# A change to a kernel

A Trainium2 kernel in Tile for eight cores. Each change is traced through the code before it is run; then its result is given, and at the end why.

## The inputs

From the reference program:

~~~python
D_MODEL = 2048
BATCH = 1
SEQ = 256
DEPTH = 1
CHUNK = 64
N_META = 16
ATT_HEADS = 16
ATT_HEAD_DIM = 128
ATT_WIDTH = ATT_HEADS * ATT_HEAD_DIM
CONV_WIDTH = D_MODEL
CONV_GROUPS = 16
CONV_K = 3
Q_BLOCK = 128
EPS = 1e-6
_IN_SIZES = (ATT_WIDTH, ATT_WIDTH, ATT_WIDTH, ATT_HEADS, ATT_WIDTH,
             CONV_WIDTH, CONV_WIDTH, CONV_WIDTH, CONV_WIDTH, D_MODEL, D_MODEL)
N_IN = 4 * ATT_WIDTH + ATT_HEADS + 4 * CONV_WIDTH + 2 * D_MODEL
kernel_name = "fox_shortconv_gated_hybrid_block"
_drawn_inputs = setup_float32
def setup_float32(seed: int = 0) -> dict:
    key = jax.random.key(0)
    ks = jax.random.split(key, 11)
    f32 = jnp.float32
    x = jax.random.normal(ks[0], (BATCH, SEQ, D_MODEL), f32)
    meta_tokens = jax.random.normal(ks[1], (N_META, D_MODEL), f32)
    norm_gain = 1.0 + 0.01 * jax.random.normal(ks[2], (DEPTH, D_MODEL), f32)
    w_in = jax.random.normal(ks[3], (DEPTH, D_MODEL, N_IN), f32) * D_MODEL ** -0.5
    b_f = (jnp.linspace(1.0, 6.0, ATT_HEADS, dtype=f32)[None, :]
           + 0.1 * jax.random.normal(ks[4], (DEPTH, ATT_HEADS), f32))
    conv_w = jax.random.normal(ks[5], (DEPTH, CONV_K, CONV_WIDTH), f32) * CONV_K ** -0.5
    w_att_o = jax.random.normal(ks[6], (DEPTH, ATT_WIDTH, D_MODEL), f32) * ATT_WIDTH ** -0.5
    w_conv_o = jax.random.normal(ks[7], (DEPTH, CONV_WIDTH, D_MODEL), f32) * CONV_WIDTH ** -0.5
    w_out = jax.random.normal(ks[8], (DEPTH, D_MODEL, D_MODEL), f32) * D_MODEL ** -0.5
    final_gain = 1.0 + 0.01 * jax.random.normal(ks[9], (D_MODEL,), f32)
    return {"x": x, "meta_tokens": meta_tokens, "norm_gain": norm_gain, "w_in": w_in,
            "b_f": b_f, "conv_w": conv_w, "w_att_o": w_att_o, "w_conv_o": w_conv_o,
            "w_out": w_out, "final_gain": final_gain}
def setup_float32(seed=0):
    import zlib
    import numpy as np
    out = dict(_drawn_inputs(seed))
    spreads = {}
    factors = {}
    for name, (base, spread) in spreads.items():
        noise = np.random.default_rng([zlib.crc32(name.encode()), seed]).standard_normal(out[name].shape)
        drawn = base * np.exp(spread * noise) if base else spread * noise
        out[name] = __import__('jax').numpy.asarray(drawn.astype(out[name].dtype))
    for name, factor in factors.items():
        out[name] = (out[name] * factor).astype(out[name].dtype)
    return out
def setup_inputs():
    return {k: jnp.asarray(v).astype(jnp.bfloat16) for k, v in setup_float32(0).items()}
~~~

## The kernel

This version passes the check below.

~~~python
import concourse.bass as bass
from concourse import mybir
from concourse.replica_groups import get_cc_xor_peer_info
from concourse.masks import make_causal_mask, make_identity
AF = mybir.ActivationFunctionType
ALU = mybir.AluOpType
BF = mybir.dt.bfloat16
F32 = mybir.dt.float32
AX = mybir.AxisListType
D = 2048
KB = 16
NM = 16
L = 256
T = NM + L
EPS = 1e-6
OFF = dict(q=0, k=2048, v=4096, f=6144, z=6160, u=8208, gb=10256, gc=12304, zc=14352, ma=16400, mc=18448)
def input_shard_spec():
    r8 = ("core_a", "core_b", "hbm")
    return {
        "b_f": (None, r8),
        "conv_w": (None, None, r8),
        "w_att_o": (None, None, r8),
        "w_conv_o": (None, None, r8),
    }
def kernel(tc, ins, outs):
    nc = tc.nc
    out = outs[0]
    with (
        tc.sbuf_pool(name="const", bufs=1) as cp,
        tc.sbuf_pool(name="wts", bufs=1) as wp,
        tc.sbuf_pool(name="act", bufs=1) as ap_,
        tc.sbuf_pool(name="tmp", bufs=2) as tp,
        tc.tile_pool(name="dram", bufs=1, space=bass.MemoryType.DRAM) as dp,
        tc.psum_pool(name="psp", bufs=4) as psp,
        tc.psum_pool(name="psa", bufs=2) as psa,
        tc.psum_pool(name="pst", bufs=2) as pst,
    ):
        with tc.manual_schedule():
            _body(tc, nc, ins, out, cp, wp, ap_, tp, dp, psp, psa, pst)
def _body(tc, nc, ins, out, cp, wp, ap_, tp, dp, psp, psa, pst):
    ALL = [list(range(8))]
    PIECES = [(0, 128), (128, 64), (192, 64)]
    TOK = [(0, NM), (NM, 128), (NM + 128, 128)]
    x = ins["x"]
    xr = ap_.tile([128, 2, D], BF, name="xr")
    mr = ap_.tile([128, 2, 128], BF, name="mr")
    gc_rows = cp.tile([16, 128], BF, name="gc_rows")
    def load_x(eng, c):
        s = bass.ts(c, 512)
        eng.dma_start(out=xr[:, :, s], in_=x[0, :, s].rearrange("(t p) d -> p t d", p=128))
    load_x(nc.sync, 0)
    pid = nc.sync.partition_id()
    nc.scalar.dma_start(out=gc_rows[:], in_=ins["norm_gain"][0].rearrange("(a b) -> a b", b=128))
    load_x(nc.scalar, 1)
    nc.scalar.preload_act_table_set("natural_log_exp_and_others")
    warm = cp.tile([128, 512], BF, name="warm", tag="sqjB")
    nc.vector.memset(warm[:], 0.0)
    wps = psa.tile([128, 512], F32, name="att")
    for i in range(5):
        nc.tensor.matmul(wps[:], lhsT=warm[:, 0:128], rhs=warm[:], start=True, stop=True)
    ident = cp.tile([128, 128], BF, name="ident")
    make_identity(nc, ident[:])
    bfb = cp.tile([128, 2], BF, name="bfb")
    fgb = cp.tile([128, 128], BF, name="fgb")
    fgw = cp.tile([128, 256], BF, name="fgw")
    cw_cols = cp.tile([128, 6], BF, name="cw_cols")
    vs = [None] + [ap_.tile([128, 256], BF, name=f"v{i}") for i in (1, 2)]
    vmeta = ap_.tile([128, 4, 128], BF, name="vmeta")
    nc.gpsimd.memset(vmeta[:], 0.0)
    pmeta = ap_.tile([128, 4, 32], BF, name="pmeta")
    nc.gpsimd.memset(pmeta[:], 0.0)
    mm = cp.tile([128, T], BF, name="mm")
    nc.vector.memset(mm[:, 0 : NM + 128], 0.0)
    make_causal_mask(nc, mm[:, NM + 128 : T], mask_val=-1e30)
    bm = [cp.tile([128, T + NM + 128], F32, name=f"bm{h}") for h in range(2)]
    onesr = cp.tile([2, T], F32, name="onesr")
    nc.vector.memset(onesr[:], 1.0)
    msx = cp.tile([128, 3], F32, name="msx")
    nc.vector.memset(msx[:], 1.0)
    ssx = cp.tile([128, 2, 4], F32, name="ssx")
    ssr = cp.tile([128, 2], F32, name="ssr")
    mhalf = cp.tile([128, 3], F32, name="mhalf")
    nc.vector.memset(mhalf[:], -0.5)
    epst = cp.tile([128, 1], F32, name="epst")
    nc.vector.memset(epst[:], EPS)
    fl = cp.tile([128, 3, 2], F32, name="fl")
    nc.vector.memset(fl[:], 0.0)
    nlp = cp.tile([128, 3, 128], BF, name="nlp")
    nc.vector.memset(nlp[:], 0.0)
    cb = cp.tile([128, T], BF, name="cb")
    nc.vector.memset(cb[:], 0.0)
    identf = cp.tile([128, 128], F32, name="identf")
    nc.vector.tensor_copy(out=identf[:], in_=ident[:])
    selv = cp.tile([128, 2], F32, name="selv")
    nc.vector.tensor_tensor(out=selv[:], in0=ident[:, 0:2], in1=ident[:, 32:34], op=ALU.add)
    nc.vector.tensor_tensor(out=selv[:], in0=selv[:], in1=ident[:, 64:66], op=ALU.add)
    sel = [cp.tile([128, 128], BF, name=f"sel{h}") for h in range(2)]
    for h in range(2):
        nc.vector.tensor_copy(out=sel[h][:], in_=selv[:, h : h + 1].to_broadcast([128, 128]))
    mself = cp.tile([128, NM], F32, name="mself")
    nc.vector.tensor_reduce(out=mself[:], in_=identf[:].rearrange("p (k t) -> p t k", k=8), op=ALU.add, axis=AX.X)
    msel = cp.tile([128, 8, NM], BF, name="msel")
    nc.vector.tensor_copy(out=msel[:], in_=mself[:].unsqueeze(1).to_broadcast([128, 8, NM]))
    onesb = cp.tile([128, 128], BF, name="onesb")
    nc.vector.memset(onesb[:], 1.0)
    W = {}
    win = ins["w_in"][0].rearrange("(k p) n -> p k n", p=128)
    issued = []
    def wdma(out_, in_):
        d = nc.sync.dma_start(out=out_, in_=in_)
        if len(issued) >= 3:
            tc.add_manual_dep(d.ins, issued[-3].ins.name, mybir.DependencyInfo(mybir.DependencyClass.Sync, mybir.DependencyReason.DATA), reason="weight stream depth")
        issued.append(d)
    def wtile(key, h):
        if key not in W:
            n = 258 if key == "v" else 256
            W[key] = [wp.tile([128, 8, n], BF, name=f"w_{key}{i}") for i in range(2)]
        return W[key][h]
    def load_w(key, h):
        t = wtile(key, h)
        wdma(t[:, :, 0:256], win[:, 8 * h : 8 * h + 8, bass.ds(pid * 256 + OFF[key], 256)])
        if key == "v":
            with nc.allow_non_contiguous_dma(reason="two forget columns"):
                wdma(t[:, :, 256:258], win[:, 8 * h : 8 * h + 8, bass.ds(pid * 2 + OFF["f"], 2)])
    def load_o(key, src):
        v = src[0].rearrange("(k p) n -> p k n", p=128)
        for h in range(2):
            wdma(wtile(key, h)[:], v[:, 8 * h : 8 * h + 8, :])
    def load_4(key, c):
        es = bass.ds(4 * (c % 2), 4)
        return nc.sync.dma_start(out=wtile(key, c // 2)[:, es, :], in_=win[:, bass.ts(c, 4), bass.ds(pid * 256 + OFF[key], 256)])
    for c in range(4):
        load_4("q", c)
        if c < 2:
            load_x(nc.sync, c + 2)
    for h in range(2):
        nc.sync.dma_start(out=mr[:, h, :], in_=ins["meta_tokens"][:, bass.ts(h, 1024)].rearrange("t (k c) -> k t c", k=8))
    for c in range(4):
        issued.append(load_4("k", c))
    for key in ("u", "gc", "v", "z", "gb", "zc", "ma", "mc"):
        for h in range(2):
            load_w(key, h)
        if key == "gc":
            with nc.allow_non_contiguous_dma(reason="six taps a channel"):
                nc.sync.dma_start(out=cw_cols[:], in_=ins["conv_w"][0].rearrange("j (a p) -> p (j a)", p=128))
        if key == "v":
            nc.sync.dma_start(out=bfb[:], in_=ins["b_f"][0:1, :].to_broadcast([128, 2]))
    for h in range(2):
        nc.sync.dma_start(out=fgw[:, bass.ts(h, 128)], in_=ins["final_gain"][bass.ds(pid * 128 + 1024 * h, 128)].unsqueeze(0).to_broadcast([128, 128]))
        nc.sync.dma_start(out=fgb[64 * h : 64 * h + 64, :], in_=ins["final_gain"][bass.ds(pid * 128 + 1024 * h, 128)].unsqueeze(0).to_broadcast([64, 128]))
    load_o("co", ins["w_conv_o"])
    load_o("ao", ins["w_att_o"])
    vo = ins["w_out"][0].rearrange("(k p) n -> p k n", p=128)
    def load_wo(h, g, after=None):
        wdma(wtile("wo", h)[:, :, bass.ts(g, 128)], vo[:, 8 * h : 8 * h + 8, bass.ds(pid * 128 + 1024 * g, 128)])
        if after is not None:
            tc.add_manual_dep(issued[-1].ins, after.ins.name, mybir.DependencyInfo(mybir.DependencyClass.Sync, mybir.DependencyReason.DATA), reason="exchange first")
    xres0 = ap_.tile([128, 2, 128], BF, name="xres0")
    xres1 = ap_.tile([128, 2, 128], BF, name="xres1")
    for g in range(2):
        nc.sync.dma_start(out=xres0[:, g, :], in_=x[0, 0:128, bass.ds(pid * 128 + 1024 * g, 128)])
        nc.sync.dma_start(out=xres1[:, g, :], in_=x[0, 128:256, bass.ds(pid * 128 + 1024 * g, 128)])
    def wk(key, kb):
        return W[key][kb // 8][:, kb % 8, :]
    gps = pst.tile([128, 16], BF, name="tr")
    nc.tensor.transpose(gps[:], gc_rows[:], ident[0:16, 0:16])
    gv = cp.tile([128, 16], F32, name="gv")
    nc.vector.tensor_copy(out=gv[:], in_=gps[:])
    hT = ap_.tile([128, KB, T], BF, name="hT")
    def meta_t():
        ps = psa.tile([128, 2, 128], BF, name="att")
        for h in range(2):
            nc.tensor.transpose(ps[:, h, :], mr[:, h, :], ident[:])
        for h in range(2):
            ks = bass.ts(h, 8)
            nc.vector.tensor_tensor(out=hT[:, ks, 0:NM], in0=ps[:, h, :].rearrange("p (k t) -> p k t", k=8), in1=gv[:, ks].unsqueeze(2).to_broadcast([128, 8, NM]), op=ALU.mult)
    def x_t(kp):
        pool, nm_ = (psp, "proj") if kp < 2 else (pst, "tr")
        ps = pool.tile([128, 2, L], BF, name=nm_)
        for e in range(2):
            c = bass.ts(2 * kp + e, 128)
            nc.tensor.transpose(ps[:, e, 0:128], xr[:, 0, c], ident[:])
            nc.tensor.transpose(ps[:, e, 128:L], xr[:, 1, c], ident[:])
        if kp % 2 == 0:
            nc.vector.tensor_tensor(out=hT[:, 2 * kp : 2 * kp + 2, NM:T], in0=ps[:], in1=gv[:, 2 * kp : 2 * kp + 2].unsqueeze(2).to_broadcast([128, 2, L]), op=ALU.mult)
        else:
            for e in range(2):
                kb = 2 * kp + e
                if kb == 15:
                    nc.vector.tensor_scalar(out=hT[:, kb, NM:T], in0=ps[:, e, :], scalar1=gv[:, kb : kb + 1], scalar2=None, op0=ALU.mult)
                else:
                    nc.scalar.activation(hT[:, kb, NM:T], ps[:, e, :], AF.Copy, scale=gv[:, kb : kb + 1])
    def proj(key, j, lo, n, within=None, at=8):
        ps = psp.tile([128, n], F32, name="proj")
        for kb in range(KB):
            if kb == at and within is not None:
                within()
            nc.tensor.matmul(ps[:], lhsT=wk(key, kb)[:, bass.ts(j, 128)], rhs=hT[:, kb, lo : lo + n], start=(kb == 0), stop=(kb == KB - 1))
        return ps
    def own(n, nm, bufs):
        return tp.tile([128, n], F32, name=nm, tag=nm, bufs=bufs)
    def f32t(n, nm):
        return tp.tile([128, n], F32, name=nm, tag="f32t", bufs=8)
    qk = [("q", 0, NM, L), ("q", 1, NM, L), ("k", 0, 0, T), ("k", 1, 0, T)]
    qkp = {}
    def qk_part(i, lo_, hi_):
        key, j, lo, n = qk[i]
        if i not in qkp:
            qkp[i] = psp.tile([128, n], F32, name="proj")
        ps = qkp[i]
        for kb in range(lo_, hi_):
            nc.tensor.matmul(ps[:], lhsT=wk(key, kb)[:, bass.ts(j, 128)], rhs=hT[:, kb, lo : lo + n], start=(kb == 0), stop=(kb == KB - 1))
    def q_pair(kb):
        for i in range(2):
            qk_part(i, kb, kb + 2)
    junk_t = [cp.tile([128, 512], BF, name="sqjA"), cp.tile([128, 256], BF, name="sqjC"), cp.tile([128, 512], BF, name="sqjB")]
    def x_sq(row, c):
        xs = xr[:, row, bass.ts(c, 512)]
        if row == 0:
            nc.scalar.activation(junk_t[0][:], xs, AF.Square, accum_out=ssx[:, 0, c : c + 1])
        else:
            nc.vector.scalar_tensor_tensor(out=junk_t[2][:], in0=xs, scalar=1.0, in1=xs, op0=ALU.mult, op1=ALU.mult, accum_out=ssx[:, 1, c : c + 1])
    for kp in range(4):
        x_t(kp)
    x_sq(0, 0)
    x_sq(1, 0)
    x_sq(1, 1)
    for c in range(4):
        q_pair(4 * c)
        if c == 3:
            meta_t()
        q_pair(4 * c + 2)
        if c < 2:
            x_t(2 * c + 4)
            x_t(2 * c + 5)
            x_sq(0, c + 1)
            x_sq(1, c + 2)
            if c == 1:
                x_sq(0, 3)
    ssp = cp.tile([128, 1], F32, name="ssp")
    mrf = mr[:].rearrange("p h c -> p (h c)")
    nc.vector.scalar_tensor_tensor(out=junk_t[1][:], in0=mrf, scalar=1.0, in1=mrf, op0=ALU.mult, op1=ALU.mult, accum_out=ssp[:])
    qk_part(2, 0, 4)
    sph = cp.tile([128, 2], BF, name="sph")
    nc.vector.tensor_copy(out=sph[:, 0:1], in_=ssp[:])
    nc.vector.tensor_tensor(out=sph[:, 1:2], in0=ssp[:], in1=sph[:, 0:1], op=ALU.subtract)
    qk_part(3, 0, 2)
    mps = psa.tile([128, 1], F32, name="att")
    for e in range(2):
        nc.tensor.matmul(mps[:], lhsT=msel[:].rearrange("p k t -> p (k t)"), rhs=sph[:, e : e + 1], start=(e == 0), stop=(e == 1))
    qk_part(3, 2, 4)
    for i in (2, 3):
        qk_part(i, 4, 8)
    bps = psa.tile([128, T], F32, name="att")
    qk_part(2, 8, 16)
    dgh, dgl = {}, {}
    nc.vector.tensor_reduce(out=ssr[:], in_=ssx[:], op=ALU.add, axis=AX.X)
    nc.vector.tensor_scalar(out=msx[:, 1:3], in0=ssr[:], scalar1=1.0 / D, scalar2=EPS, op0=ALU.mult, op1=ALU.add)
    nc.vector.tensor_scalar(out=msx[0:NM, 0:1], in0=mps[0:NM, :], scalar1=1.0 / D, scalar2=EPS, op0=ALU.mult, op1=ALU.add)
    rsx = cp.tile([128, 3], F32, name="rsx")
    nc.gpsimd.tensor_tensor(out=rsx[:], in0=msx[:], in1=mhalf[:], op=ALU.pow)
    rs = {i: rsx[0 : TOK[i][1], i : i + 1] for i in range(3)}
    for i in (0, 1, 2):
        n = TOK[i][1]
        dgh[i] = cp.tile([128, n], BF, name=f"dgh{i}")
        nc.vector.tensor_scalar(out=dgh[i][:], in0=ident[:, 0:n], scalar1=rsx[:, i : i + 1], scalar2=None, op0=ALU.mult)
    for i in (0, 1, 2):
        n = TOK[i][1]
        dgl[i] = cp.tile([128, n], BF, name=f"dgl{i}")
        nc.vector.scalar_tensor_tensor(out=dgl[i][:], in0=ident[:, 0:n], scalar=rsx[:, i : i + 1], in1=dgh[i][:], op0=ALU.mult, op1=ALU.subtract)
    for b in range(3):
        o_, n_ = TOK[b]
        nc.tensor.matmul(bps[:, o_ : o_ + n_], lhsT=onesb[:], rhs=dgh[b][:], start=True, stop=False)
        nc.tensor.matmul(bps[:, o_ : o_ + n_], lhsT=onesb[:], rhs=dgl[b][:], start=False, stop=True)
    qk_part(3, 8, 16)
    rsb = cp.tile([128, T], F32, name="rsb")
    nc.vector.tensor_copy(out=rsb[:], in_=bps[:])
    qT = ap_.tile([128, 2, L], BF, name="qT")
    kT = ap_.tile([128, 2, T], BF, name="kT")
    for j in range(2):
        nc.vector.scalar_tensor_tensor(out=qT[:, j, :], in0=qkp[j][:], scalar=128.0 ** -0.5, in1=rsb[:, NM:T], op0=ALU.mult, op1=ALU.mult)
    for j in range(2):
        nc.vector.tensor_tensor(out=kT[:, j, :], in0=qkp[2 + j][:], in1=rsb[:], op=ALU.mult)
    rsb2 = cp.tile([128, T], F32, name="rsb2")
    nc.vector.tensor_tensor(out=rsb2[:], in0=rsb[:], in1=rsb[:], op=ALU.mult)
    t1s = {}
    def conv_u(j):
        pu = proj("u", j, NM - 2, L + 2)
        t1s[j] = own(L + 2, "t1", 2)
        nc.vector.tensor_tensor(out=t1s[j][:], in0=pu[:], in1=rsb2[:, NM - 2 : T], op=ALU.mult)
    conv_u(0)
    conv_u(1)
    def v_forget():
        for i in (0, 1, 2):
            o_, n = TOK[i]
            ps = psp.tile([128, 258], F32, name="proj")
            if i == 0:
                for kk in range(4):
                    for g in range(4):
                        kb = 4 * g + kk
                        nc.tensor.matmul(ps[32 * g : 32 * g + NM, :], lhsT=hT[:, kb, 0:NM], rhs=wk("v", kb), start=(kk == 0), stop=(kk == 3))
                src = tp.tile([NM, 258], F32, name="vm", tag="f32t", bufs=8)
                nc.vector.tensor_copy(out=src[:], in_=ps[0:NM, :])
                for g in range(1, 4):
                    nxt = tp.tile([NM, 258], F32, name="vm", tag="f32t", bufs=8)
                    nc.vector.tensor_tensor(out=nxt[:], in0=ps[32 * g : 32 * g + NM, :], in1=src[:], op=ALU.add)
                    src = nxt
            else:
                for kb in range(KB):
                    nc.tensor.matmul(ps[:], lhsT=hT[:, kb, o_ : o_ + n], rhs=wk("v", kb), start=(kb == 0), stop=(kb == KB - 1))
                src = ps
            nc.vector.scalar_tensor_tensor(out=fl[0:n, i, :], in0=src[:, 256:258], scalar=rs[i], in1=bfb[0:n, :], op0=ALU.mult, op1=ALU.add)
            if i == 0:
                vm = src
            else:
                nc.scalar.activation(vs[i][0:n, :], src[:, 0:256], AF.Copy, scale=rs[i])
        ab = cp.tile([128, 6], F32, name="ab")
        flf = fl[:].rearrange("p a b -> p (a b)")
        nc.vector.scalar_tensor_tensor(out=ab[:], in0=flf, scalar=-1.0, in1=flf, op0=ALU.mult, op1=ALU.min)
        ex = cp.tile([128, 6], F32, name="ex")
        nc.scalar.activation(ex[:], ab[:], AF.Exp)
        lnv = cp.tile([128, 6], F32, name="lnv")
        nc.scalar.activation(lnv[:], ex[:], AF.Ln, bias=1.0)
        for r in range(4):
            nc.scalar.activation(vmeta[32 * r : 32 * r + NM, r, :], vm[:, bass.ts(r // 2, 128)], AF.Copy, scale=rs[0])
        mx = cp.tile([128, 6], F32, name="mx")
        nc.vector.tensor_scalar(out=mx[:], in0=flf, scalar1=-1.0, scalar2=0.0, op0=ALU.mult, op1=ALU.max)
        nl = cp.tile([128, 3, 2], F32, name="nl")
        nc.vector.tensor_tensor(out=nl[:].rearrange("p a b -> p (a b)"), in0=mx[:], in1=lnv[:], op=ALU.add)
        for lo, hi, n in ((0, 1, NM), (1, 3, 128)):
            nc.vector.tensor_copy(out=nlp[0:n, lo:hi, 0:2], in_=nl[0:n, lo:hi, :])
            nc.vector.tensor_tensor(out=nlp[0:n, lo:hi, 32:34], in0=nl[0:n, lo:hi, :], in1=nlp[0:n, lo:hi, 0:2], op=ALU.subtract)
    a_mine = ap_.tile([128, 2, L], BF, name="a_mine")
    c_mine = ap_.tile([128, 2, L], BF, name="c_mine")
    a_all = ap_.tile([128, 8, 2, L], BF, name="a_all", tag="xr")
    c_all = ap_.tile([128, 8, 2, L], BF, name="c_all")
    m_mine = [ap_.tile([128, 2, n], BF, name=f"m_mine{i}") for i, (_, n) in enumerate(PIECES)]
    m_all = [wp.tile([128, 8, 2, n], BF, name=f"m_all{i}", tag=f"w_{('k0', 'k1', 'v0')[i]}") for i, (_, n) in enumerate(PIECES)]
    o_all = [ap_.tile([128, 8, 65 + i // 2], F32, name=f"o_all{i}") for i in range(4)]
    o_mine = [t[:, 0, :] for t in o_all]
    for i in range(4):
        nc.gpsimd.memset(o_all[i][:, 1:8, :], 0.0)
    with tc.collective(
        replica_groups=ALL,
        shared_outs=[a_all[:], c_all[:]] + [t[:] for t in m_all] + [t[:, 1:8, :] for t in o_all],
        sems=8,
    ) as cc:
        def gather(slot, every, mine, pat):
            inc = cc.remote_dma_broadcast_einops(every, mine, remote_sem=cc.sems[slot], repeat=pat)
            cc.wait_inc(cc.sems[slot], inc, acquire=[every])
        cwv = cp.tile([128, 6], F32, name="cwv")
        nc.vector.tensor_copy(out=cwv[:], in_=cw_cols[:])
        acc4 = {}
        cus = {}
        def conv_cu(j, pg):
            cu = f32t(L + 2, "cu")
            nc.vector.tensor_tensor(out=cu[:], in0=pg[:], in1=t1s[j][:], op=ALU.mult)
            cus[j] = cu
        def conv_taps(j):
            cu = cus[j]
            cw = [cwv[:, 2 * i + j : 2 * i + j + 1] for i in range(3)]
            a1 = f32t(L, "a1")
            nc.scalar.activation(a1[:], cu[:, 0:L], AF.Copy, scale=cw[0])
            a2 = f32t(L, "a2")
            nc.vector.scalar_tensor_tensor(out=a2[:], in0=cu[:, 1 : L + 1], scalar=cw[1], in1=a1[:], op0=ALU.mult, op1=ALU.add)
            a3 = f32t(L, "a3")
            nc.vector.scalar_tensor_tensor(out=a3[:], in0=cu[:, 2 : L + 2], scalar=cw[2], in1=a2[:], op0=ALU.mult, op1=ALU.add)
            acc4[j] = own(L, "a4", 2)
            nc.gpsimd.tensor_tensor(out=acc4[j][:], in0=a3[:], in1=rsb[:, NM:T], op=ALU.mult)
        bias, sps, pns, sbs, nms, pes, sms = {}, {}, {}, {}, {}, {}, {}
        def att_cum():
            cum = pst.tile([128, T], F32, name="tr")
            for i in range(3):
                o_, n = TOK[i]
                nc.tensor.matmul(cum[:, o_ : o_ + n], lhsT=nlp[:, i, :], rhs=ident[:, 0:n], start=True, stop=True)
            c0 = tp.tile([2, T], F32, name="c0", tag="f32t", bufs=8)
            nc.vector.tensor_copy(out=c0[:], in_=cum[32:34, :])
            c1 = tp.tile([2, T], F32, name="c1", tag="f32t", bufs=8)
            cr = tp.tile([2, T], F32, name="cr", tag="f32t", bufs=8)
            nc.vector.tensor_tensor(out=cr[:], in0=cum[0:2, :], in1=c0[:], op=ALU.add)
            nc.vector.tensor_tensor_scan(out=c1[:], data0=onesr[:], data1=cr[:], initial=0.0, op0=ALU.mult, op1=ALU.add)
            nc.vector.tensor_copy(out=cb[0:2, :], in_=c1[:])
            c2 = tp.tile([2, T], F32, name="c2", tag="f32t", bufs=8)
            nc.vector.tensor_tensor(out=c2[:], in0=c1[:], in1=cb[0:2, :], op=ALU.subtract)
            nc.vector.tensor_copy(out=cb[32:34, :], in_=c2[:])
            nc.vector.tensor_tensor(out=cb[64:66, :], in0=c2[:], in1=cb[32:34, :], op=ALU.subtract)
        bcs = {}
        def att_bias():
            for h in range(2):
                bcs[h] = pst.tile([128, T], F32, name="tr")
                nc.tensor.matmul(bcs[h][:], lhsT=sel[h][:], rhs=cb[:], start=True, stop=True)
        def att_bias_mask(h):
            nc.vector.tensor_tensor(out=bm[h][:, 0 : NM + 128], in0=bcs[h][:, 0 : NM + 128], in1=mm[:, 128:T], op=ALU.add)
            nc.vector.tensor_tensor(out=bm[h][:, NM + 128 :], in0=bcs[h][:], in1=mm[:], op=ALU.add)
        def att_s(h, qt):
            kn = NM + 128 * (qt + 1)
            s = psa.tile([128, T], F32, name="att")
            nc.tensor.matmul(s[:, 0:kn], lhsT=qT[:, h, bass.ts(qt, 128)], rhs=kT[:, h, 0:kn], start=True, stop=True)
            sps[h, qt] = s
        def att_sm1(h, qt):
            kn = NM + 128 * (qt + 1)
            s = sps[h, qt]
            nm = tp.tile([128, 1], F32, name="nm")
            lo = 0 if qt == 0 else NM + 128
            t = tp.tile([128, T], F32, name="t")
            nc.vector.tensor_tensor_reduce(out=t[:, 0:kn], in0=s[:, 0:kn], in1=bm[h][:, lo : lo + kn], scale=-1.0, scalar=3.0e38, op0=ALU.add, op1=ALU.min, accum_out=nm[:])
            p = tp.tile([128, T], BF, name="p")
            sm = tp.tile([128, 1], F32, name="sm")
            nc.scalar.activation(p[:, 0:kn], t[:, 0:kn], AF.Exp, bias=nm[:], scale=-1.0, accum_out=sm[:])
            pes[h, qt], sms[h, qt] = p, sm
        def att_sm2(h, qt):
            kn = NM + 128 * (qt + 1)
            ri = tp.tile([128, 1], F32, name="ri")
            nc.vector.reciprocal(out=ri[:], in_=sms[h, qt][:])
            pn = ap_.tile([128, T], BF, name=f"pn{h}{qt}")
            nc.vector.tensor_scalar(out=pn[:, NM:kn], in0=pes[h, qt][:, NM:kn], scalar1=ri[:], scalar2=None, op0=ALU.mult)
            nc.vector.tensor_scalar(out=pmeta[:, 2 * h + qt, 0:NM], in0=pes[h, qt][:, 0:NM], scalar1=ri[:], scalar2=None, op0=ALU.mult)
            pns[h, qt] = pn
        pTs, adone = {}, {}
        def att_t(h, qt):
            nk = qt + 1
            tps = pst.tile([128, 2, 128], BF, name="tr")
            for i in range(nk):
                nc.tensor.transpose(tps[:, i, :], pns[h, qt][:, TOK[i + 1][0] : TOK[i + 1][0] + 128], ident[:])
            pT = tp.tile([128, 2, 128], BF, name="pT", bufs=4)
            nc.vector.tensor_copy(out=pT[:, 0:nk, :], in_=tps[:, 0:nk, :])
            pTs[h, qt] = pT
        def att_tm():
            tps = psa.tile([128, 128], BF, name="att")
            nc.tensor.transpose(tps[:], pmeta[:].rearrange("p r c -> p (r c)"), ident[:])
            pT = ap_.tile([128, 128], BF, name="pTm")
            nc.vector.tensor_copy(out=pT[:], in_=tps[:])
            pTs["meta"] = pT
        def att_pv(h, gz):
            ops = psa.tile([128, 256], F32, name="att")
            for qt in range(2):
                for i in range(1, qt + 2):
                    nc.tensor.matmul(ops[:, bass.ts(qt, 128)], lhsT=vs[i][:, bass.ts(h, 128)], rhs=pTs[h, qt][:, i - 1, :], start=(i == 1), stop=False)
                nc.tensor.matmul(ops[:, bass.ts(qt, 128)], lhsT=vmeta[:, 2 * h + qt, :], rhs=pTs["meta"][:], start=False, stop=True)
            adone[h] = nc.vector.tensor_tensor(out=a_mine[:, h, :], in0=ops[:], in1=gz[:], op=ALU.mult)
        def evac_z(ps):
            zs = own(L, "zs", 4)
            nc.vector.tensor_tensor(out=zs[:], in0=ps[:], in1=rsb[:, NM:T], op=ALU.mult)
            return zs
        def silu(zs):
            sg = f32t(L, "sg")
            nc.scalar.activation(sg[:], zs[:], AF.Sigmoid)
            gz = own(L, "gz", 2)
            nc.vector.tensor_tensor(out=gz[:], in0=zs[:], in1=sg[:], op=ALU.mult)
            return gz
        def conv_out(j, pb):
            o5 = own(L, "o5", 2)
            nc.vector.tensor_tensor(out=o5[:], in0=pb[:], in1=acc4[j][:], op=ALU.mult)
            return o5
        for j in range(2):
            conv_cu(j, proj("gc", j, NM - 2, L + 2))
            conv_taps(j)
        v_forget()
        zs0 = evac_z(proj("z", 0, NM, L))
        zs1 = evac_z(proj("z", 1, NM, L, att_cum, 2))
        pb0 = proj("gb", 0, NM, L)
        att_bias()
        for h in range(2):
            att_bias_mask(h)
        o5 = [conv_out(0, pb0)]
        for qt in range(2):
            att_s(0, qt)
        for qt in range(2):
            att_sm1(0, qt)
        pb1 = proj("gb", 1, NM, L)
        for qt in range(2):
            att_sm2(0, qt)
        o5.append(conv_out(1, pb1))
        for qt in range(2):
            att_s(1, qt)
        for qt in range(2):
            att_sm1(1, qt)
        pzc0 = proj("zc", 0, NM, L)
        for qt in range(2):
            att_sm2(1, qt)
        zsc0 = evac_z(pzc0)
        for qt in range(2):
            att_t(0, qt)
        pzc1 = proj("zc", 1, NM, L, att_tm)
        gz0 = silu(zs0)
        cdone = []
        def c_out(j, gz):
            cdone.append(nc.vector.tensor_tensor(out=c_mine[:, j, :], in0=o5[j][:], in1=gz[:], op=ALU.mult))
        gzc = silu(zsc0)
        c_out(0, gzc)
        for qt in range(2):
            att_t(1, qt)
        gz1 = silu(zs1)
        att_pv(0, gz0)
        c_out(1, silu(evac_z(pzc1)))
        gather(1, c_all[:], c_mine[:], "R p j t -> S p R j t")
        sgm = {}
        sg_all = cp.tile([128, 4, L], F32, name="sg_all", tag="sqjA")
        for key in ("ma", "mc"):
            for j in range(2):
                ps = proj(key, j, NM, L)
                if (key, j) == ("ma", 0):
                    att_pv(1, gz1)
                    gather(0, a_all[:], a_mine[:], "R p j t -> S p R j t")
                zs = evac_z(ps)
                sg = sg_all[:, 2 * (key == "mc") + j, :]
                nc.scalar.activation(sg, zs[:], AF.Sigmoid)
                sgm[key, j] = sg
                if (key, j) == ("ma", 0):
                    load_wo(0, 0, adone[1])
                    load_wo(1, 0)
                    load_wo(0, 1)
        nc.scalar.preload_act_table_set("sqrt_and_others")
        def branch(key, every, j, o_, n):
            ps = psp.tile([128, n], F32, name="proj")
            for kb in range(KB):
                nc.tensor.matmul(ps[:], lhsT=wk(key, kb)[:, bass.ts(j, 128)], rhs=every[:, kb // 2, kb % 2, o_ : o_ + n], start=(kb == 0), stop=(kb == KB - 1))
            return ps
        mdone = {}
        def merge(i):
            o_, n = PIECES[i]
            ycs = []
            for j in range(2):
                yc = branch("co", c_all, j, o_, n)
                y1 = tp.tile([128, n], F32, name="y1", tag="y1", bufs=4)
                nc.vector.tensor_tensor(out=y1[:], in0=yc[:], in1=sgm["mc", j][:, o_ : o_ + n], op=ALU.mult)
                ycs.append(y1)
            for j in range(2):
                ya = branch("ao", a_all, j, o_, n)
                y2 = tp.tile([128, n], F32, name="y2", tag="y2")
                nc.vector.tensor_tensor(out=y2[:], in0=ya[:], in1=sgm["ma", j][:, o_ : o_ + n], op=ALU.mult)
                mdone[i] = nc.vector.tensor_tensor(out=m_mine[i][:, j, :], in0=ycs[j][:], in1=y2[:], op=ALU.add)
            gather(2 + i, m_all[i][:], m_mine[i][:], "R p j t -> S p R j t")
        def outp_mm(i):
            if i == 0:
                ps = []
                for g in range(2):
                    pg = psp.tile([128, 128], F32, name="proj")
                    nc.tensor.matmul(pg[:], lhsT=ident[:], rhs=xres0[:, g, :], start=True, stop=False)
                    for kb in range(KB):
                        nc.tensor.matmul(pg[:], lhsT=m_all[0][:, kb // 2, kb % 2, :], rhs=wk("wo", kb)[:, bass.ts(g, 128)], start=False, stop=(kb == KB - 1))
                    ps.append(pg)
            else:
                ps = psp.tile([128, 128], F32, name="proj")
                for g in range(2):
                    nc.tensor.matmul(ps[64 * g : 64 * g + 64, :], lhsT=ident[:, bass.ts(i - 1, 64)], rhs=xres1[:, g, :], start=True, stop=False)
                for kb in range(KB):
                    for g in range(2):
                        nc.tensor.matmul(ps[64 * g : 64 * g + 64, :], lhsT=m_all[i][:, kb // 2, kb % 2, :], rhs=wk("wo", kb)[:, bass.ts(g, 128)], start=False, stop=(kb == KB - 1))
            return ps
        def outp_evac(i, ps):
            for g in range(2 if i == 0 else 1):
                pg = ps[g] if i == 0 else ps
                gain = fgw[:, bass.ts(g, 128)] if i == 0 else fgb[:]
                o = o_mine[g if i == 0 else i + 1]
                junk = tp.tile([128, 128], F32, name="rj", tag="rj")
                nc.scalar.activation(junk[:], pg[:], AF.Square, scale=D ** -0.5, accum_out=o[:, 64:65])
                nc.vector.tensor_tensor(out=o[:, 0:64].bitcast(BF), in0=pg[:], in1=gain, op=ALU.mult)
                if i:
                    nc.scalar.activation(o[64:128, 65:66], o[0:64, 64:65], AF.Copy)
                    nc.vector.tensor_copy(out=o[0:64, 65:66], in_=o[64:128, 64:65])
        def outp(i):
            outp_evac(i, outp_mm(i))
        OSEM = (5, 5, 6, 7)
        def send_out(which):
            for arm in tc.SwitchCoreId([mybir.EngineType.Pool]):
                rank = arm.logical % 8
                base = arm.logical - rank
                total = 0
                for r in range(1, 8):
                    total += bin(get_cc_xor_peer_info(base + r, r, node_id_4=arm.node_id_4).peer_dma_mask).count("1")
                for i in which:
                    if rank:
                        to = get_cc_xor_peer_info(arm.logical, rank, node_id_4=arm.node_id_4)
                        cc.remote_dma(o_all[i][:, rank, :], o_mine[i], remote_sem=cc.sems[OSEM[i]], pid=to.peer_pid, routing_id=to.peer_routing_id, dma_engine_mask=to.peer_dma_mask)
                if not rank:
                    for sem in sorted({OSEM[i] for i in which}):
                        share = [i for i in which if OSEM[i] == sem]
                        cc.wait_inc(cc.sems[sem], total * len(share), acquire=[o_all[i][:, 1:8, :] for i in share])
        fos, rfs, fsq = {}, {}, {}
        def norm_s(i):
            st = tp.tile([128, 1], F32, name="st")
            sj = tp.tile([128, 8], F32, name=f"sj{i}")
            a, b = (o_all[0][:, :, 64], o_all[1][:, :, 64]) if i == 0 else (o_all[i + 1][:, :, 64], o_all[i + 1][:, :, 65])
            nc.vector.tensor_tensor_reduce(out=sj[:], in0=a, in1=b, scale=1.0, scalar=0.0, op0=ALU.add, op1=ALU.add, accum_out=st[:])
            fsq[i] = tp.tile([128, 1], F32, name=f"fsq{i}")
            nc.scalar.activation(fsq[i][:], st[:], AF.Sqrt, bias=epst[:])
        def norm_r(i):
            rfs[i] = tp.tile([128, 1], F32, name=f"rf{i}")
            nc.vector.reciprocal(out=rfs[i][:], in_=fsq[i][:])
        def norm_f(i, h, lo, n, eng):
            if i not in fos:
                fos[i] = ap_.tile([128, 2048 if i == 0 else 1024], BF, name=f"fo{i}", **(dict(tag="xr") if i == 0 else {}))
            src = o_all[h if i == 0 else i + 1][:, lo : lo + n, 0:64].bitcast(BF)
            base = 1024 * h + 128 * lo
            fo3 = fos[i][:, base : base + 128 * n].rearrange("p (r c) -> p r c", c=128)
            if eng is nc.vector:
                nc.vector.tensor_scalar(out=fo3, in0=src, scalar1=rfs[i][:], scalar2=None, op0=ALU.mult)
            else:
                nc.scalar.activation(fo3, src, AF.Copy, scale=rfs[i][:])
        def store(i, h, lo, n):
            o_, t = PIECES[i]
            base = 1024 * h + 128 * lo
            if i == 0:
                dst = out[0, 0:128, base : base + 128 * n]
            else:
                dst = out[0, o_ : o_ + t, :].rearrange("t (h c) -> h t c", h=2)[:, :, base : base + 128 * n]
            nc.sync.dma_start(out=dst, in_=fos[i][:, base : base + 128 * n])
        merge(0)
        load_wo(1, 1, mdone[0])
        merge(1)
        merge(2)
        outp(0)
        send_out((0, 1))
        outp(1)
        ps2 = outp_mm(2)
        norm_s(0)
        norm_r(0)
        outp_evac(2, ps2)
        send_out((2, 3))
        norm_f(0, 0, 0, 6, nc.vector)
        norm_f(0, 0, 6, 2, nc.scalar)
        store(0, 0, 0, 8)
        norm_f(0, 1, 0, 2, nc.scalar)
        norm_s(1)
        norm_f(0, 1, 2, 6, nc.vector)
        store(0, 1, 0, 8)
        norm_r(1)
        norm_f(1, 0, 6, 2, nc.scalar)
        norm_f(1, 0, 0, 6, nc.vector)
        store(1, 0, 0, 8)
        norm_s(2)
        norm_r(2)
        norm_f(2, 0, 0, 6, nc.vector)
        store(2, 0, 0, 6)
        norm_f(2, 0, 6, 2, nc.vector)
        store(2, 0, 6, 2)
~~~

## The check

Each version is built for the chip and then run in the instruction-level simulator with its race detector on. The run must end, and the outputs must be finite and agree with the reference within bounds. A version can fail by a data race, a semaphore race, a deadlock, NaN or inf, wrong values, a read of memory that it has not written, or a refusal by the build. The simulator fills memory that was never written with NaN and refuses most reads of bytes that still belong to an earlier tile. Tile gives a tile its slot at its first write; tiles of one tag take their slots in the order in which the code first writes them, while other ready work may be reordered; a deadlock over slots is found when the kernel is built. The race detector takes semaphore waits and drains, with what follows from them, as order. Queue order serves between TensorE's matmuls and transposes, except in the row-tile case below; on another engine it does not order a compute instruction's write after an earlier compute instruction's read, whatever the distance. It also counts as data races, when nothing orders them, two engines on one PSUM bank and 32-partition quadrant, reads included; two matmuls from different row tiles of one tiling mode into one bank and quadrant; and two Pool instructions in which different Q7 cores both read or both write the same 16 partitions, the cores being counted from each operand's start partition. A wait on an engine's compute instruction covers its earlier compute instructions. Most reads of SBUF or PSUM bytes last written under another tensor's name are refused, padding included.

## Change 1, to the kernel above

~~~diff
--- before.py
+++ after.py
@@ -343,7 +343,7 @@
     with tc.collective(
         replica_groups=ALL,
         shared_outs=[a_all[:], c_all[:]] + [t[:] for t in m_all] + [t[:, 1:8, :] for t in o_all],
-        sems=8,
+        sems=5,
     ) as cc:
         def gather(slot, every, mine, pat):
             inc = cc.remote_dma_broadcast_einops(every, mine, remote_sem=cc.sems[slot], repeat=pat)
@@ -561,7 +561,7 @@
                     nc.vector.tensor_copy(out=o[0:64, 65:66], in_=o[64:128, 64:65])
         def outp(i):
             outp_evac(i, outp_mm(i))
-        OSEM = (5, 5, 6, 7)
+        OSEM = (0, 0, 1, 2)
         def send_out(which):
             for arm in tc.SwitchCoreId([mybir.EngineType.Pool]):
                 rank = arm.logical % 8
~~~

### Trace

1. Hunk 1: `sems=8` becomes `sems=5`, so `cc.sems` has indices 0 to 4. Hunk 2: `OSEM` changes from (5, 5, 6, 7) to (0, 0, 1, 2), read in `send_out` by `remote_sem=cc.sems[OSEM[i]]` and by the `cc.wait_inc` there. No buffer, bank, tag or shape changes.

2. Index bounds. Gathers use slot 1 (`c_all`), slot 0 (`a_all`) and `gather(2 + i, ...)`, which gives 2, 3, 4. `OSEM` uses 0, 1, 2. The highest index is 4, inside five semaphores.

3. New users per semaphore. Sem 0: the `a_all` gather, then `o_all[0]` and `o_all[1]`. Sem 1: the `c_all` gather, then `o_all[2]`. Sem 2: the `m_all[0]` gather, then `o_all[3]`. Sems 3 and 4 keep one gather each. Previously each semaphore served one wait; now three serve two.

4. Does the second wait count from the first one's total? Both calls pass an increment: `inc` from the broadcast, then `total * len(share)`. For `which=(0, 1)`, `sorted({OSEM[i] ...})` is [0] with `share` [0, 1], so the amount is 2 * total; for (2, 3) it is [1, 2] with one total each. The name `wait_inc` suggests a running target, but its body is not printed. The verdict should not rest on it.

5. Sem 0: can a peer's `o_all[0]` increment arrive before this core's `a_all` wait is met? A peer sends only after `outp(0)`, whose matmuls read `m_all[0]` from all eight cores. This core's part, `m_mine[0]`, comes from `branch("ao", a_all, ...)`, which reads all 16 blocks of `a_all`. That read follows the wait, so every foreign `o` increment follows it too. The chain holds for both `o_all[0]` and `o_all[1]`.

6. Sem 1: the first merge reads `c_all` in `branch("co", c_all, j, o_, n)` before `m_mine[0]` is written. A peer's `o_all[2]` comes from `outp(1)` or later and needs `m_all[1]`, hence this core's later merge. The sem 1 wait precedes it by the same chain.

7. Sem 2: the earlier wait guards `m_all[0]`, and its first reader is `outp_mm(0)`. The TensorE order is merge(0), merge(1), merge(2), then `outp(0)`. What must a peer have before it sends `o_all[3]`? It runs `outp_mm(2)`, needing this core's `m_mine[2]`. That piece is made by merge(2) from `c_all`, `a_all` and `sgm`; none of these reads `m_all[0]`. So the data chain does not put this core's sem 2 wait ahead of the peer's increment.

8. Could the wait itself stand on Pool between the broadcasts, so that `gather(4, ...)` issues only after sem 2 is met? The evidence is in `send_out`: `cc.wait_inc` sits under `if not rank`, inside one arm of `tc.SwitchCoreId`. If it emitted an instruction into that arm, ranks 1 to 7 would never wait for `o_all`, whose regions `norm_s` reads on every core, though only rank 0 is sent any. I take it for a wait bound through `acquire=[...]` to the readers, not a Pool instruction at the call, though the placement does not show it. Where exactly it is emitted is not printed.

9. Followed with readers as waiters: core A broadcasts its three merge pieces. Core P receives everything, finishes `outp_mm(2)`, and sends `o_all[3]` to A, raising A's sem 2. Core Q's `m_mine[0]` may have reached P but not yet A; its arrival at P says nothing about A. A's sem 2 can then reach the first target on P's increments while Q's block is missing. The Trainium skill's DMA page warns of this: two DMAs in flight sharing a semaphore let early completions of one fill the other's count.

10. Other places: `o_all` memsets, the `1:8` regions and the masks in `total` are unchanged, and each send still targets its own slot. No cycle appears, since every expected increment is still issued.

11. Sems 0 and 1 close through the merge data chain. Sem 2 closes only if the wait blocks Pool before `gather(4, ...)`, and the rank-0 placement does not show whether it does. The forecast is a semaphore race on sem 2, between the `m_all[0]` wait and the `o_all[3]` increments, with a real chance of passing because the wait's emission is unseen.

Verdict before the run: it fails with a semaphore race (chance of passing: 40 in 100).

### Result

The version failed with a semaphore race.

~~~text
concourse.bass_interp.WorkerRaceCondition: Worker process crashed during simulation: 1 (exit code 1)
Worker 1 raised bass_rust.SemaphoreRace: core 3 (I-2321) increments semaphore 103:collective_2_88 from 16 to 32 and is ordered neither after PE (I-8190)'s wait for it >= 16 nor after core 0 (I-1052) (incremented it to 2), core 3 (I-1052) (incremented it to 4), core 6 (I-1052) (incremented it to 6), core 5 (I-1052) (incremented it to 8), core 7 (I-1052) (incremented it to 10), core 4 (I-1052) (incremented it to 12), core 2 (I-1052) (incremented it to 14), core 1 (I-1052) (incremented it to 16), which that wait counted: on hardware it may land first and be what that wait saw instead.
~~~

## Trying a fix

Step 9 found this: PE (I-8190)'s wait for 16 is likely `outp_mm(0)` reading `m_all[0]`; the eight I-1052 broadcasts add 2 each, and core 3's I-2321 adds 16, likely for `o_all[3]`. `OSEM[3]` can join slot 1, whose first wait, for `c_all`, precedes every `m_mine` piece.

~~~diff
--- before.py
+++ after.py
@@ -562,5 +562,5 @@
         def outp(i):
             outp_evac(i, outp_mm(i))
-        OSEM = (0, 0, 1, 2)
+        OSEM = (0, 0, 1, 1)
         def send_out(which):
             for arm in tc.SwitchCoreId([mybir.EngineType.Pool]):
~~~

Slot 1's first wait guards `c_all`; a peer's `o_all[2]` or `o_all[3]` needs this core's merge pieces, made after that wait. `send_out((2, 3))` then announces one count of `2 * total` with both buffers acquired, as slot 0 does. `norm_s(1)` now waits for `o_all[3]` too, but every send precedes it in the code, so no cycle is expected. The risk left is an order on slots 0 or 1 that the detector does not see. Chance of passing: 88 in 100.

The patched version passed the check.

The run confirms that the patched version passes, though it was not run on a chip. The patch cures the fault and keeps the change: `sems=5` stays, and slots 0 and 1 are still shared, while slot 2 serves its gather alone again. It gives up an overlap, since `norm_s(1)` now also waits for `o_all[3]`. The two links that the try marked as likely are borne out: slot 2 had only the `m_all[0]` gather and `o_all[3]` as users, TensorE reads `m_all[0]` only in `outp_mm(0)`, and the patch moves only `o_all[3]` off that slot. The code shows no other place to mend.

## Why change 1 failed

The rule, from the message and the tools' source: a remote increment that a wait did not count must be ordered after that wait or after the increments that it counted, and `cc.wait_inc` by default holds no engine, while accesses of the acquired buffer wait for its count. Before the change, `OSEM = (5, 5, 6, 7)` kept the `o_all` exchanges off the gather semaphores.

On a chip no harm is shown here, though by the message the increment may land first on hardware and be what the wait saw instead.

The trace in hindsight. Step 7 decided it: a peer's `o_all[3]` depends on `m_mine[2]`, and nothing this core does to make that piece reads `m_all[0]`. Step 9 followed this to the reported pair.

Steps 7, 9 and 11 pass over `norm_s(0)`, which the code puts before `outp_evac(2)`. It gives no order here: `send_out` sends only under `if rank:`, so this core, core 0, sends no `o_all[0]` for which the sender's VectorE could wait there. The message credits no such order either. The stale read in step 9 was not shown by any run.

Step 8 rested on the unprinted body of `cc.wait_inc`, inferred from its place under `if not rank`; the tools' source confirms that by default it holds no engine. Step 4's doubt about running totals did not matter to the fault. The patched version still shares semaphores 0 and 1, and its pass supports steps 5 and 6.

To carry over. When two exchanges are put on one collective semaphore, check that each increment of the second is ordered after this core's wait for the first, for example because its sender needs data that this core produced after that wait, or else after the increments that the first wait counted. Data made before the wait gives no such order: `merge(2)` makes the piece that a peer needs for `o_all[3]`, but it comes before `outp(0)`, the first reader of `m_all[0]`.
